# A change to a kernel

A Trainium2 kernel in raw Bass. Each change is traced through the code before it is run; then its result is given, and at the end why.

## The inputs

From the reference program:

~~~python
D_MODEL = 1024
BATCH = 1
SEQ = 256
DEPTH = 2
MEM_LEN = 256
HEAD_DIM = 64
LRU_WIDTH = 256
LRU_BLOCKS = 4
LRU_BLOCK = LRU_WIDTH // LRU_BLOCKS
CONV_WIDTH = 4
LRU_C = 8.0
FOX_HEADS = 8
FOX_WIDTH = FOX_HEADS * HEAD_DIM
RET_HEADS = 4
RET_WIDTH = RET_HEADS * HEAD_DIM
MIX_WIDTH = LRU_WIDTH + FOX_WIDTH + RET_WIDTH
SPLIT_SIZES = (LRU_WIDTH, LRU_WIDTH, FOX_WIDTH, FOX_WIDTH, FOX_WIDTH, FOX_HEADS, RET_WIDTH, RET_WIDTH, RET_WIDTH, RET_WIDTH)
IN_WIDTH = sum(SPLIT_SIZES)
CROSS_HEADS = 4
CROSS_HEAD_DIM = D_MODEL // CROSS_HEADS
D_FF = ((8 * D_MODEL + 3 * 256 - 1) // (3 * 256)) * 256
Q_BLOCK = 128
RET_CHUNK = 128
ROPE_THETA = 10000.0
EPS = 1e-6
NSA_HEADS = 8
NSA_KV_HEADS = 2
CMP_LEN = 32
CMP_STRIDE = 16
CMP_HIDDEN = 256
SLC_LEN = 64
SLC_TOPN = 16
NSA_WINDOW = 512
FORCE_SCORE = 1e4
SB_HEADS = 4
SWA_HEADS = 4
SWA_KV_HEADS = 2
SWA_WINDOW = 128
NUM_BUCKETS = 32
MAX_DISTANCE = 128
N_BIAS_HEADS = NSA_HEADS + SWA_HEADS
D_FF_2 = 2816
NORM_EPS = 1e-6
def setup_inputs(seed=0):
    out = dict(first_inputs(seed))
    for name, value in second_inputs(seed + 1).items():
        if name != "x":
            out[name + "_2"] = value
    return out
def setup_inputs(seed=0):
    import zlib
    import numpy as np
    out = dict(_drawn_inputs(seed))
    spreads = {}
    factors = {'post_mix_g': 2.709,
     'b_rg': 8.0,
     'b_ig': 8.0,
     'pre_cross_g': 3.152,
     'post_cross_g': 2.76,
     'pre_ffn_g': 2.673,
     'post_ffn_g': 3.909,
     'ffn1_norm_2': 8.0,
     'mix_norm_2': 8.0,
     'nsa_q_norm_2': 8.0,
     'nsa_k_norm_2': 8.0,
     'nsa_cmp_k_w1_2': 2.901,
     'nsa_cmp_k_w2_2': 2.865,
     'swa_q_norm_2': 8.0,
     'swa_k_norm_2': 8.0,
     'swa_sinks_2': 42.338,
     'ffn2_norm_2': 8.0}
    for name, (base, spread) in spreads.items():
        noise = np.random.default_rng([zlib.crc32(name.encode()), seed]).standard_normal(out[name].shape)
        drawn = base * np.exp(spread * noise) if base else spread * noise
        out[name] = __import__('jax').numpy.asarray(drawn.astype(out[name].dtype))
    for name, factor in factors.items():
        out[name] = (out[name] * factor).astype(out[name].dtype)
    return out
~~~

## The kernel

This version passes the check below. Parts that the changes do not touch are left out, as marked.

~~~python
from contextlib import ExitStack, contextmanager
import numpy as np
import concourse.bass as bass
from concourse import mybir
F32 = mybir.dt.float32
F32R = mybir.dt.float32r
I32 = mybir.dt.int32
ACT = mybir.ActivationFunctionType
ALU = mybir.AluOpType
AX = mybir.AxisListType
P = 128
D = 1024
KT = D // P
S = 256
ST = S // P
DEPTH = 2
HD = 64
EPS = 1e-6
FF = 2816
FT = FF // P
BIG = -8e30
LOWEST = -3e38
COLS = 256
SLOT = KT * COLS
HK = KT // 2
RING = 4
N_CMP = (S - 32) // 16 + 1
# ... lines 28 to 33 left out
    at, out = 0, {}
# ... lines 35 to 38 left out
SM1, SM1_W = columns(pre_mix=KT, post_mix=KT, pre_cross=KT, post_cross=KT, pre_ffn=KT, post_ffn=KT,
                     conv_w=8, conv_b=2, b_rg=2, b_ig=2, lam=2, fox_b=1, w_rg=256, w_ig=256)
# ... lines 41 to 45 left out
class Counter:
    def __init__(self, loops, name, step=1):
        self.loops, self.name, self.step = loops, name, step
        self.sem = loops.nc.alloc_semaphore(name)
        self.done = 0
        loops.counters.append(self)
    def did(self, instruction):
        instruction.then_inc(self.sem, self.step)
        self.done += self.step
        return self.at(self.done)
    def at(self, value):
        return Mark(self, value, tuple(self.loops.open))
    def now(self):
        return self.at(self.done)
class Mark:
    def __init__(self, counter, value, loops):
        self.counter, self.value, self.loops = counter, value, loops
    def number(self):
        out = self.value
        for loop in self.loops:
# ... lines 66 to 76 left out
    def keep(self, label, mark):
        self.found["keep " + label] = mark.value - self.start[mark.counter.name]
        self.kept[label] = mark.counter
    def last(self, label, counter):
        off = self.known.get("keep " + label, 0)
        return counter.at(self.start[counter.name] + off - self.adds(counter.name))
# ... lines 83 to 87 left out
    def run(self, rounds, engines=mybir.ALL_ENGINES):
        loop = Loop(self.n, self.known)
        self.n += 1
        for c in self.counters:
            loop.start[c.name] = c.done
        for e in self.engines:
            e.passed.clear()
            e.settle()
        with self.nc.Fori(0, rounds, engines=engines) as i:
            loop.i = i
            self.open.append(loop)
            yield loop
            self.open.pop()
        for e in self.engines:
            e.passed.clear()
        for c in self.counters:
            add = c.done - loop.start.get(c.name, 0)
            loop.found[c.name] = add
            c.done = loop.start.get(c.name, 0) + rounds * add
        if self.final:
            assert loop.found == loop.known, f"loop {loop.key} adds otherwise than counted"
        else:
            loop.known.update(loop.found)
class Engine:
    def __init__(self, loops, eng, name):
        self.eng, self.counter, self.passed = eng, Counter(loops, "steps_" + name), {}
        self.settled = loops.nc.alloc_semaphore("settled_" + name)
        loops.engines.append(self)
    def wait(self, *marks):
        for m in marks:
            if m is None:
                continue
            if isinstance(m, (list, tuple)):
                self.wait(*m)
                continue
            key = (m.counter.name, m.loops)
            if m.value <= self.passed.get(key, 0):
                continue
            self.passed[key] = m.value
            self.eng.wait_ge(m.counter.sem, m.number())
    def did(self, instruction):
        return self.counter.did(instruction)
    def settle(self):
        self.eng.sem_inc(self.settled)
    def now(self):
        return self.counter.now()
def build(nc, A, known, final):
    L = Loops(nc, known, final)
    pe, act, dve, pool = (Engine(L, e, n) for e, n in (
        (nc.tensor, "pe"), (nc.scalar, "act"), (nc.vector, "dve"), (nc.gpsimd, "pool")))
    T, AC, V, G = nc.tensor, nc.scalar, nc.vector, nc.gpsimd
    def sb(name, shape, dt=F32):
        return nc.alloc_sbuf_tensor(name, shape, dt)[tuple(slice(None) for _ in shape)]
    def sb_at(name, shape, dt, offset):
        return nc.alloc_sbuf_tensor_at(name, shape, dt, offset=offset)[tuple(slice(None) for _ in shape)]
# ... lines 143 to 145 left out
    proj = sb_at("proj", [P, 13, 2, COLS], F32, base)
    gates = sb_at("gates", [P, 24, S], F32, base + 13 * 2048)
    hid_hi = sb_at("hid_hi", [P, FT, S], F32R, base)
    hid_lo = sb_at("hid_lo", [P, FT, S], F32R, base + FT * 1024)
    lru_at = [base + 13 * 2048 + n * 2048 for n in range(8)]
    xc, lru_r, lru_i, lru_a, lru_t, lru_u, lru_h, lru_g = (
        sb_at(f"lru{n}", [P, 2, S], F32, at) for n, at in enumerate(lru_at))
    mem_hi = sb_at("mem_hi", [P, KT, S], F32R, base + 13 * 2048 + 24 * 1024)
    mem_lo = sb_at("mem_lo", [P, KT, S], F32R, base + 13 * 2048 + 24 * 1024 + 8192)
    table = sb_at("table", [P, 12, S], F32, base + 13 * 2048 + 24 * 1024)
    raw = [sb(f"raw{r}", [P, HK, COLS]) for r in range(RING)]
    w_hi = [sb(f"w_hi{r}", [P, HK, COLS], F32R) for r in range(RING)]
    w_lo = [sb(f"w_lo{r}", [P, HK, COLS], F32R) for r in range(RING)]
    x = sb("x", [P, KT, S])
    xn = sb("xn", [P, KT, S])
    xn_hi, xn_lo = sb("xn_hi", [P, KT, S], F32R), sb("xn_lo", [P, KT, S], F32R)
    y_hi, y_lo = sb("y_hi", [P, KT, S], F32R), sb("y_lo", [P, KT, S], F32R)
    sq = sb("sq", [P, KT, S])
    con = sb("con", [P, CON_W])
    ones = sb("ones", [P, P])
# ... lines 166 to 171 stand in the diff
    stat = sb("stat", [P, 8, 32])
    f8 = act_t[0:8]
    tbl34 = sb("tbl34", [34, 12])
    avg = sb("avg", [P, P])
    eps_t = sb("eps_t", [P, 2])
    kv_c = sb("kv_c", [P, 16 + 2 * HD])
    rows_8 = sb_at("rows_8", [8, 8 * P], F32, base + 45056)
# ... lines 179 to 184 stand in the diff
    acc = [two(bank[i]) for i in range(2, 6)]
    misc = [two(bank[6]), two(bank[7])]
# ... lines 187 to 189 left out
    used = Counter(L, "halves_used")
    hi_done, lo_done = Counter(L, "halves_hi"), Counter(L, "halves_lo")
# ... lines 192 to 197 left out
    with nc.Fori(1, 2 * N_SLOTS // RING, engines=[mybir.EngineType.SP]) as i:
        for r in range(RING):
            nc.sync.wait_ge(lo_done.sem, i * RING + (r - RING + 1))
            load(i * RING + r, r)
    def split():
        for _ in range(2):
            m = hi_done.done
            r = m % RING
            loaded[r].done += 16
            free = used.at(m - RING + 1) if m >= RING else None
            act.wait(loaded[r].now(), free)
            hi = hi_done.did(AC.activation(w_hi[r], raw[r], ACT.Copy))
            dve.wait(hi, free)
            lo_done.did(V.tensor_tensor(w_lo[r], raw[r], w_hi[r].bitcast(F32), ALU.subtract))
    def halves(ahead=True):
# ... lines 213 to 216 left out
        for half in range(2):
            m = used.done
            pe.wait(lo_done.at(m + 1))
            yield half, m % RING
            assert used.done == m + 1
    def products(out, lhs, rhs, first):
        for j, (a, b) in enumerate([(lhs[0], rhs[0]), (lhs[0], rhs[1]), (lhs[1], rhs[0])]):
            m = T.matmul(out, a, b, start=first and j == 0, stop=True, skip_group_check=True)
# ... lines 225 to 232 stand in the diff
                                 [t[:, half * HK + k, :] for t in (hi, lo)], half == 0 and k == 0 and ct == cts[0])
            got = used.did(m)
        return got
    def slot_rows(out, hi, lo, ahead=True):
        for half, r in halves(ahead):
            for rt in range(ST):
                for k in range(HK):
                    m = products(out[:, rt, :], [t[:, half * HK + k, rt * P:(rt + 1) * P] for t in (hi, lo)],
                                 tile(r, k, slice(0, COLS)), half == 0 and k == 0 and rt == 0)
            got = used.did(m)
        return got
# ... lines 244 to 247 left out
    x_in = got_x.did(G.dma_start(x, A["x"]))
    got_mem = Counter(L, "got_mem", 16)
    mem_in = got_mem.did(G.dma_start(xn, A["mem"]))
# ... lines 251 to 266 left out
    for h in range(12):
        pe.wait(vec_out.get(h - 2))
        m = pe.did(T.matmul(bank[h % 2][:, 0:VEC], bcast[:, h, :], onehot, start=True, stop=True))
        dve.wait(m)
# ... lines 271 to 365 stand in the diff
    mem_g = c("mem_g")
# ... lines 367 to 385 stand in the diff
    C3 = float(TWO_PI - C1 - C2)
# ... lines 387 to 393 left out
    for out, quarter in ((sin, 0.0), (cos, 0.25)):
# ... lines 395 to 406 left out
        m = dve.did(V.tensor_scalar(red, red, -float(np.float32(3.1415925)), None, ALU.max))
# ... lines 408 to 413 stand in the diff
    def slot_of(t, n):
        return t[:, bass.ds(n, 1), :, :].rearrange("p o a s -> p (o a) s")
# ... lines 416 to 418 left out
    with L.run(DEPTH) as layer:
        l = layer.i
        sm = lambda name: small[:, SM1[name]]
        pool.wait(pe.now(), act.now(), dve.now())
        small_in = got_small.did(G.dma_start(small[:, 0:SM1_W], A["small1"][bass.ds(l, 1)].rearrange("o p c -> (o p) c")))
# ... lines 424 to 450 stand in the diff
        a = act.did(AC.activation(f8[:, 1, :], f8[:, 1, :], ACT.Ln, bias=one[0:8]))
# ... lines 452 to 454 left out
        m = dve.did(V.tensor_tensor_scan(f8[:, 1, :], ones_row, f8[:, 0, :], 0.0, ALU.mult, ALU.add))
# ... lines 456 to 469 stand in the diff
            w = lambda n: small[:, SM1["conv_w"].start + 2 * n + ct:SM1["conv_w"].start + 2 * n + ct + 1]
# ... lines 471 to 478 left out
        for dst, name in ((misc[0], "w_rg"), (misc[1], "w_ig")):
            for ct in range(2):
                m = T.matmul(dst[:, ct, :], sm(name)[:, ct * P:(ct + 1) * P], xc[:, ct, :], start=True, stop=True)
        gated = pe.did(m)
        act.wait(gated)
        for dst, src, b in ((lru_r, misc[0], "b_rg"), (lru_i, misc[1], "b_ig")):
# ... lines 485 to 499 left out
        for ct in range(2):
# ... lines 501 to 514 left out
        for ct in range(2):
            m = dve.did(V.tensor_tensor_scan(lru_h[:, ct, :], lru_a[:, ct, :], lru_u[:, ct, :], 0.0, ALU.mult, ALU.add))
# ... lines 517 to 522 stand in the diff
            pe.wait(read.get(h - 2))
# ... lines 524 to 529 left out
        def fox_scores(h):
            q, k = proj[head_rows(h), h // 4, (h // 2) % 2, :], proj[head_rows(h), 2 + h // 4, (h // 2) % 2, :]
            out = acc[h % 2].rearrange("p a s -> p (a s)")
            pe.wait(scored.get(h - 2))
# ... lines 534 to 536 left out
        def fox_softmax(h, ready):
# ... lines 538 to 540 left out
            dve.wait(ready, transposed.get(h - 2))
# ... lines 542 to 558 left out
        def causal_transpose(n, lg, dst_bank, dst, ready, free):
            pe.wait(ready, free)
# ... lines 561 to 587 left out
        for n, src in enumerate((rq, rk)):
# ... lines 589 to 593 left out
            dve.wait(act.now())
# ... lines 595 to 599 left out
        read = {}
        for h in range(4):
            q, k = lru_a[head_rows(h), h // 2, :], lru_t[head_rows(h), h // 2, :]
            b = acc[h % 2].rearrange("p a s -> p (a s)")
            pe.wait(read.get(h - 2))
            T.matmul(b[:, 0:S], k[:, 0:P], q[:, :], start=True, stop=True)
            m = pe.did(T.matmul(b[:, S:S + P], k[:, P:S], q[:, P:S], start=True, stop=True))
            dve.wait(m, read.get(("v", h - 2)))
# ... lines 608 to 610 left out
            pe.wait(read[h])
# ... lines 612 to 614 left out
        act.wait(read[("v", 3)])
# ... lines 616 to 628 left out
        m = dve.did(V.tensor_tensor(yr, yr, rinv, ALU.mult))
# ... lines 630 to 644 stand in the diff
            pe.wait(act.now())
        scored, transposed, valued, ysplit, probs, pTs = {}, {}, {}, {}, {}, {}
        for n in range(4 + 2):
            if n < 4:
                h = n
                pe.wait(scored.get(h - 2))
# ... lines 651 to 656 left out
                dve.wait(m, scored.get(h - 2))
# ... lines 658 to 660 left out
                act.wait(m, transposed.get(h - 2))
# ... lines 662 to 672 left out
            if 1 <= n < 5:
                h = n - 1
                pe.wait(probs[h], pTs.get(h - 1))
# ... lines 676 to 680 left out
                act.wait(transposed[h], valued.get(h - 2))
                pTs[h] = act.did(AC.activation(probT[h % 2][:, 0, :], bank[4 + h % 2], ACT.Copy))
            if n >= 2:
                h = n - 2
                pe.wait(pTs[h], ysplit.get(h - 2))
# ... lines 686 to 688 left out
                                     probT[h % 2][:, 0, kt * S:(kt + 1) * S], start=kt == 0, stop=kt == 1)
# ... lines 690 to 699 stand in the diff
    got_table.did(G.dma_start(table[:, 0:11, :], by_row[:, 0:11 * VEC].rearrange("p (h v) -> p h v", v=VEC)[:, :, 0:S]))
    table_in = got_table.did(G.dma_start(table[:, 11, :], by_row[:, 11 * VEC:11 * VEC + S]))
    got_y2 = x_ready
    with L.run(DEPTH) as layer:
        l = layer.i
        sm = lambda name: small[:, SM2[name]]
        pool.wait(pe.now(), act.now(), dve.now())
        small_in = got_small.did(G.dma_start(small[:, 0:SM2_W], A["small2"][bass.ds(l, 1)].rearrange("o p c -> (o p) c")))
# ... lines 708 to 739 stand in the diff
                    a = [t[:, half * HK + k, :] for t in (hi, lo)]
                    products(out[:, 0, :], tile(r, k, slice(0, P)), a, half == 0 and k == 0)
                    for rt in range(ST):
                        mm = products(out[:, 1, rt * P:(rt + 1) * P], [t[:, rt * P:(rt + 1) * P] for t in a],
                                      tile(r, k, slice(P, 2 * P)), False)
                got = used.did(mm)
            return got
        norm_n = [0]
        root_read = [None, None]
        def squares(tiles, ready):
            n, w = norm_n[0], tiles.shape[1]
            norm_n[0] += 1
            dst = sq[:, 2 * (n % 4):2 * (n % 4) + w, :]
            act.wait(ready, squares_read.get(n - 4))
            return n, act.did(AC.activation(dst, tiles, ACT.Square))
        squares_read, roots_read = {}, {}
        def head_norm(tiles, gain, squared):
# ... lines 757 to 759 left out
            pe.wait(m, roots_read.get(n - 2))
# ... lines 761 to 796 left out
        def cmp_hidden(which, part):
            pe.wait(parts[which], parts.get(("hid", 0)))
# ... lines 799 to 810 left out
        def cmp_out(which):
            w2 = small[:, SM2["w2v" if which else "w2k"]].rearrange("p (t d) -> p t d", t=2)
            pe.wait(parts[("hid", which)])
            for g in range(2):
                for t in range(2):
# ... lines 816 to 818 left out
                    else:
                        mm = T.matmul(misc[1][0:N_CMP, 0, g * HD:(g + 1) * HD], h, w2[:, t, :], start=t == 0, stop=t == 1)
# ... lines 821 to 826 left out
        def cmp_k_norm(ready):
# ... lines 828 to 831 left out
            dve.wait(m)
# ... lines 833 to 839 stand in the diff
        head_norm(proj[:, 0, :, :], sm("nsa_q"), s0)
# ... lines 841 to 844 left out
        project(6)
# ... lines 846 to 852 stand in the diff
        cmp_hidden(1, 0)
        project(8, slot_rows)
        head_norm(proj[:, 7, 0:1, :], sm("swa_k"), s4)
# ... lines 856 to 872 stand in the diff
            pe.wait(free[n % 2])
            pending.append((n, slot_T(dense[n % 2], xn_hi, xn_lo)))
# ... lines 875 to 882 stand in the diff
            e.wait(pe.now(), act.now(), dve.now())
        def nsa_scores(h):
# ... lines 885 to 887 left out
            pe.wait(scored.get(h - 1))
            for b in range(2):
                k, out = proj[pr, 2, b, :], bank[2 + b]
                T.matmul(out[:, 0:S], q[:, P:S], k, start=True, stop=True)
                mm = T.matmul(out[:, S:S + P], q[:, 0:P], k[:, 0:P], start=True, stop=True)
# ... lines 893 to 898 left out
        def nsa_exps(h, ready):
            lg = logit[h % 2]
            s6 = stat[:, 0:4, 8 * (h % 2):8 * (h % 2) + 6]
            dve.wait(ready, transposed.get(h - 2))
# ... lines 903 to 914 left out
        def nsa_weights(h, ready):
            lg = logit[h % 2]
            s6 = stat[:, 0:4, 8 * (h % 2):8 * (h % 2) + 6]
            dve.wait(ready, gate_ready)
# ... lines 919 to 969 left out
        scored, transposed, valued, ysplit, pTs, read = {}, {}, {}, {}, {}, {}
# ... lines 971 to 1048 left out
        def sb_sums(h, ready):
            ab = bank[5]
            pe.wait(ready, read.get(("a", h - 1)))
# ... lines 1052 to 1060 left out
            act.wait(m, read.get(("v", h - 2)))
            read[("w", h)] = act.did(AC.activation(probT[1][:, h % 2, 0:384], zt, ACT.Exp))
        def sb_values(h):
            o = bank[7]
            pe.wait(read[("w", h)], read.get(("y", h // 2 - 1)))
# ... lines 1066 to 1069 left out
        for n in range(4 + 2):
# ... lines 1071 to 1081 left out
                sb_sums(n, sp)
            if n >= 2:
# ... lines 1084 to 1089 stand in the diff
        up_banks = [dense[0], dense[1], acc[0]]
        with L.run(2) as loop:
            for half in range(2):
                b = loop.i * 4 + half * 2
                before = loop.last("merged1", dve.counter) if half == 0 else low
                pe.wait(before)
                for part, r in halves():
                    for k in range(HK):
                        n = 0 if part == 0 else 1 + k // 2
                        for ct in range(2):
                            mm = products(up_banks[n][:, ct, :], tile(r, k, slice(ct * P, (ct + 1) * P)),
# ... lines 1101 to 1103 left out
                act.wait(gates_read if half else loop.last("gates_read1", dve.counter))
# ... lines 1105 to 1107 left out
                dve.wait(got, before, sg)
# ... lines 1109 to 1117 left out
                hh = act.did(AC.activation(xn_hi[:, bass.ds(b, 2), :], t3[0], ACT.Copy))
                dve.wait(hh)
                low = dve.did(V.tensor_tensor(xn_lo[:, bass.ds(b, 2), :], t3[0],
                                              xn_hi[:, bass.ds(b, 2), :].bitcast(F32), ALU.subtract))
                if half:
# ... lines 1123 to 1132 stand in the diff
    pool.wait(out_done)
# ... lines 1134 to 1155 left out
    half = HD // 2
# ... lines 1157 to 1169 left out
def lay_out(a):
# ... lines 1171 to 1177 left out
    at = [0]
    def put(block):
        for half in range(2):
# ... lines 1181 to 1185 left out
    def ffn(gate, up, down):
        for c in range(0, FF, COLS):
            put(pair(gate[:, c:c + COLS]))
            put(pair(up[:, c:c + COLS]))
        for j in range(FT // 2):
            put(pair(down[2 * j * P:2 * (j + 1) * P]))
# ... lines 1192 to 1211 left out
        for name, src in (("conv_b", "conv_b"), ("b_rg", "b_rg"), ("b_ig", "b_ig"), ("lam", "lru_lambda")):
# ... lines 1213 to 1221 left out
        (nq, nkc, nvc, nks, nvs, nkw, nvw, ngate, sq, sk, sv, wq, wk, wv, bgate) = np.split(w, np.cumsum(
            [512, 128, 128, 128, 128, 128, 128, 24, 256, 256, 256, 256, 128, 128, 3072])[:-1], axis=1)
# ... lines 1224 to 1240 left out
        up = np.concatenate([a["w_up_nsa_2"][l][by_group8], a["w_up_sb_2"][l], a["w_up_swa_2"][l][by_group4]], 0)
# ... lines 1242 to 1245 left out
        for name, src in (("ffn1", "ffn1_norm_2"), ("mix", "mix_norm_2"), ("ffn2", "ffn2_norm_2")):
            s[:, SM2[name]] = cols(a[src][l])
        for name, src in (("nsa_q", "nsa_q_norm_2"), ("nsa_k", "nsa_k_norm_2"), ("swa_q", "swa_q_norm_2"),
                          ("swa_k", "swa_k_norm_2")):
# ... lines 1250 to 1252 left out
        for name, src in (("w2k", "nsa_cmp_k_w2_2"), ("w2v", "nsa_cmp_v_w2_2")):
# ... lines 1254 to 1258 left out
    bias = np.zeros((34, 12), np.float32)
    bias[0:32] = a["rel_bias_2"]
    bias[32] = BIG / 8
    bias[33, 8:] = BIG / 8
    return {
        "stream": stream, "x": feature_major(a["x"]), "mem": feature_major(a["mem"]),
# ... lines 1265 to 1270 stand in the diff
    for n in ("x", "mem"):
# ... lines 1272 to 1277 stand in the diff
    from concourse.bass_utils import run_bass_kernel_spmd
# ... lines 1279 to 1286 left out
~~~

## The check

Each version is built for the chip and then run in the instruction-level simulator with its race detector on. The run must end, and the outputs must be finite and agree with the reference within bounds. A version can fail by a data race, a semaphore race, a deadlock, NaN or inf, wrong values, a read of memory that it has not written, or a refusal by the build. The simulator fills memory that was never written with NaN and refuses most reads of bytes that still belong to an earlier tile.

## Change 1, to the kernel above

~~~diff
--- before.py
+++ after.py
@@ -166,6 +166,7 @@
     ones_row = sb("ones_row", [8, S])
     small = sb("small", [P, max(SM1_W, SM2_W)])
     root, rinv = sb("root", [P, 2, S]), sb("rinv", [P, 2, S])
+    scale, scale_col = sb("scale", [P, S]), sb("scale_col", [P, 4])
     act_t = sb("act_t", [P, 2, S])
     logit = [sb(f"logit{i}", [P, 2, 512]) for i in range(2)]
     probT = [sb(f"probT{i}", [P, 2, 512]) for i in range(2)]
@@ -179,6 +180,7 @@
     cos, sin = (sb_at(n, [P, S], F32, base + 45056 + 4096 + at) for n, at in (("cos", 0), ("sin", 1024)))
     onehot = sb_at("onehot", [34, VEC], F32, lru_at[3])
     c_late, c_early = xn, sq.rearrange("p a s -> p (a s)")[:, 0:8 * P].rearrange("p (h s) -> p h s", h=8)
+    print("left", nc.sbuf_bytes_remaining)
     bank = [nc.alloc_psum_tensor(f"bank{i}", [P, 512], F32)[:, :] for i in range(8)]
     two = lambda b: b.rearrange("p (a s) -> p a s", a=2)
     dense = [two(bank[0]), two(bank[1])]
@@ -225,8 +227,10 @@
         return m
     def tile(r, k, cols):
         return [t[r][:, k, cols] for t in (w_hi, w_lo)]
-    def slot_T(out, hi, lo, ahead=True, cts=(0, 1)):
+    def slot_T(out, hi, lo, ahead=True, cts=(0, 1), fed=None):
         for half, r in halves(ahead):
+            if fed:
+                pe.wait(fed[2 * half:2 * half + 2])
             for ct in cts:
                 for k in range(HK):
                     m = products(out[:, ct, :], tile(r, k, slice(ct * P, (ct + 1) * P)),
@@ -271,95 +275,159 @@
         vec_out[h] = dve.did(V.tensor_copy(vec_sb[:, h, :], bank[h % 2][:, 0:VEC]))
     pool.wait(vec_out[11])
     skew_out = wrote_vec.did(G.dma_start(A["skew"].rearrange("(p h v) -> p h v", h=12, v=VEC), vec_sb))
-    def mean_square(src_of, n_src, out, after, also=None):
-        sums = None
-        for b in range(n_src):
-            act.wait(after[b])
-            s = act.did(AC.activation(sq[:, 2 * b:2 * b + 2, :], src_of(b), ACT.Square))
-            pe.wait(s)
-            for k in (2 * b, 2 * b + 1):
-                sums = T.matmul(out, avg, sq[:, k, :], start=k == 0, stop=k == KT - 1)
-        return pe.did(sums)
-    def inverse_root(src, w, ready):
-        act.wait(ready)
-        m = act.did(AC.activation(root_f[:, 0:w], src, ACT.Sqrt, bias=eps))
-        dve.wait(m)
-        return dve.did(V.reciprocal(rinv_f[:, 0:w], root_f[:, 0:w]))
     root_f = root.rearrange("p a s -> p (a s)")
     rinv_f = rinv.rearrange("p a s -> p (a s)")
     pool.did(G.memset(eps_t[:, 0:1], EPS))
     eps_set = pool.did(G.memset(eps_t[:, 1:2], 1.0))
     eps, one = eps_t[:, 0:1], eps_t[:, 1:2]
-    def norm_in(src, gain, hi, lo, src_ready, free):
-        ms = mean_square(lambda b: src[:, 2 * b:2 * b + 2, :], 4, misc[0][:, 0, :], [src_ready] * 4)
-        r = inverse_root(misc[0][:, 0, :], S, ms)
-        dve.wait(free, r)
+    scale_2 = scale.unsqueeze(1).broadcast_to([P, 2, S])
+    def pair_of(b):
+        return slice(2 * b, 2 * b + 2)
+    def load_sqrt():
+        act.did(AC.activation(scale_col[:, 2:3], eps, ACT.Sqrt))
+    def sum_squares(src_of, after, adder):
+        for b in range(4):
+            act.wait(after[b])
+            m = act.did(AC.activation(sq[:, pair_of(b), :], src_of(b), ACT.Square))
+            if b:
+                adder.wait(m)
+                m = adder.did(adder.eng.tensor_tensor(sq[:, 0:2, :], sq[:, 0:2, :], sq[:, pair_of(b), :], ALU.add))
+                adder.wait(m)
+        return m
+    def mean_square(summed, out):
+        pe.wait(summed)
+        for k in range(2):
+            m = T.matmul(out, avg, sq[:, k, :], start=k == 0, stop=k == 1)
+        return pe.did(m)
+    def inverse_root(src, w, ready, bias=eps):
+        act.wait(ready)
+        m = act.did(AC.activation(root_f[:, 0:w], src, ACT.Sqrt, bias=bias))
+        dve.wait(m)
+        return dve.did(V.reciprocal(rinv_f[:, 0:w], root_f[:, 0:w]))
+    def norm_in(gain, hi, lo, update, free):
+        load_sqrt()
+        updated, his, marks = [], [], []
         act.wait(free)
-        marks = []
-        for b in range(4):
+        dve.wait(free)
+        for b in range(5):
+            if b < 4:
+                updated.append(update(b))
+                act.wait(updated[b])
+                for k in (2 * b, 2 * b + 1):
+                    m = act.did(AC.activation(hi[:, k, :], x[:, k, :], ACT.Copy, scale=gain[:, k:k + 1]))
+                his.append(m)
+            if b:
+                dve.wait(his[b - 1])
+                for k in (2 * b - 2, 2 * b - 1):
+                    m = dve.did(V.scalar_tensor_tensor(lo[:, k, :], x[:, k, :], gain[:, k:k + 1],
+                                                       hi[:, k, :].bitcast(F32), ALU.mult, ALU.subtract))
+                marks.append(m)
+        return marks, sum_squares(lambda b: x[:, pair_of(b), :], updated, pool)
+    def norm_scale(summed, by_rows=False):
+        m = mean_square(summed, misc[0][:, 0, :])
+        if by_rows:
+            for rt in range(ST):
+                for k in range(2):
+                    mm = T.matmul(misc[1][:, 0, rt:rt + 1], sq[:, k, rt * P:(rt + 1) * P], avg[:, 0:1],
+                                  start=k == 0, stop=k == 1)
+            m = pe.did(mm)
+        act.wait(m)
+        m = act.did(AC.activation(root[:, 0, :], misc[0][:, 0, :], ACT.Sqrt, bias=eps))
+        if by_rows:
+            m = act.did(AC.activation(scale_col[:, 2:4], misc[1][:, 0, 0:2], ACT.Sqrt, bias=eps))
+        dve.wait(m)
+        m = dve.did(V.reciprocal(scale, root[:, 0, :]))
+        if by_rows:
+            m = dve.did(V.reciprocal(scale_col[:, 0:2], scale_col[:, 2:4]))
+        return m
+    def norm_add(gain, ready, scaled=False):
+        load_sqrt()
+        if scaled:
+            m = dve.did(V.scalar_tensor_tensor(root[:, 1, :], root[:, 0, :], EPS, root[:, 0, :], ALU.mult, ALU.mult))
+        ms = mean_square(sum_squares(lambda b: acc[b], ready, dve), misc[0][:, 0, :])
+        if scaled:
+            dve.wait(m, ms)
+            m = dve.did(V.tensor_tensor(root[:, 1, :], misc[0][:, 0, :], root[:, 1, :], ALU.add))
+            r = inverse_root(root[:, 1, :], S, m, 0.0)
+        else:
+            r = inverse_root(misc[0][:, 0, :], S, ms)
+        def update(b):
+            dve.wait(r)
             for k in (2 * b, 2 * b + 1):
-                n = dve.did(V.scalar_tensor_tensor(xn[:, k, :], src[:, k, :], gain[:, k:k + 1], rinv[:, 0, :],
-                                                   ALU.mult, ALU.mult))
-            pair = slice(2 * b, 2 * b + 2)
-            act.wait(n)
-            h = act.did(AC.activation(hi[:, pair, :], xn[:, pair, :], ACT.Copy))
-            dve.wait(h)
-            marks.append(dve.did(V.tensor_tensor(lo[:, pair, :], xn[:, pair, :], hi[:, pair, :].bitcast(F32),
-                                                 ALU.subtract)))
-        return marks[-1]
-    def norm_add(gain, ready):
-        ms = mean_square(lambda b: acc[b], 4, misc[0][:, 0, :], ready)
-        r = inverse_root(misc[0][:, 0, :], S, ms)
-        dve.wait(r)
-        for k in range(KT):
-            n = dve.did(V.scalar_tensor_tensor(sq[:, k, :], acc[k // 2][:, k % 2, :], gain[:, k:k + 1],
-                                               rinv[:, 0, :], ALU.mult, ALU.mult))
-        dve.wait(n)
-        return dve.did(V.tensor_tensor(x, x, sq, ALU.add))
+                n = dve.did(V.scalar_tensor_tensor(sq[:, k, :], acc[b][:, k % 2, :], gain[:, k:k + 1],
+                                                   rinv[:, 0, :], ALU.mult, ALU.mult))
+            dve.wait(n)
+            return dve.did(V.tensor_tensor(x[:, pair_of(b), :], x[:, pair_of(b), :], sq[:, pair_of(b), :], ALU.add))
+        return update
     def split_out(hi, lo, psum, ready):
         act.wait(ready)
         h = act.did(AC.activation(hi, psum, ACT.Copy))
         dve.wait(h)
         return dve.did(V.tensor_tensor(lo, psum, hi.bitcast(F32), ALU.subtract))
-    def ffn(hi, lo, ready, last_ahead):
-        pe.wait(ready)
-        act.wait(pe.now(), dve.now(), act.now())
-        dve.wait(pe.now(), act.now())
-        pe.wait(act.now(), dve.now())
-        with L.run(FF // COLS) as loop:
-            j = loop.i
-            pe.wait(loop.last("silu", act.counter))
-            up_free = loop.last("up", dve.counter)
-            gate = slot_T(dense[0], hi, lo)
-            act.wait(gate, up_free)
-            silu = act.did(AC.activation(act_t, dense[0], ACT.Silu))
-            loop.keep("silu", silu)
-            pe.wait(up_free)
-            up = slot_T(dense[1], hi, lo)
-            dve.wait(up, silu)
+    def ffn(gain, update, last_ahead):
+        before = [pe.now(), act.now(), dve.now()]
+        fed, summed = norm_in(gain, xn_hi, xn_lo, update, pe.now())
+        act.wait(before)
+        dve.wait(before)
+        pe.wait(before)
+        def gate(fed=None):
+            return slot_T(dense[0], xn_hi, xn_lo, fed=fed)
+        def silu(got):
+            dve.wait(got, dve.now())
+            g = dve.did(V.tensor_tensor(act_t, dense[0], scale_2, ALU.mult))
+            act.wait(g)
+            return g, act.did(AC.activation(act_t, act_t, ACT.Silu))
+        def hidden(j, got, gated):
+            at = bass.ds(j * 2, 2)
+            dve.wait(got, gated)
             h = dve.did(V.tensor_tensor(act_t, act_t, dense[1], ALU.mult))
             act.wait(h)
-            hh = act.did(AC.activation(hid_hi[:, bass.ds(j * 2, 2), :], act_t, ACT.Copy))
+            hh = act.did(AC.activation(hid_hi[:, at, :], act_t, ACT.Copy))
             dve.wait(hh)
-            low = dve.did(V.tensor_tensor(hid_lo[:, bass.ds(j * 2, 2), :], act_t,
-                                          hid_hi[:, bass.ds(j * 2, 2), :].bitcast(F32), ALU.subtract))
-            loop.keep("up", low)
+            dve.did(V.tensor_tensor(hid_lo[:, at, :], act_t, hid_hi[:, at, :].bitcast(F32), ALU.subtract))
+            return h
+        got = gate(fed)
+        dve.wait(norm_scale(summed))
+        read0, gated = silu(got)
+        with L.run(FF // COLS - 1) as loop:
+            pe.wait(loop.last("up read", dve.counter))
+            up = slot_T(dense[1], xn_hi, xn_lo)
+            loop.keep("up read", hidden(loop.i, up, loop.last("gated", act.counter)))
+            pe.wait(loop.last("gate read", dve.counter))
+            read0, gated = silu(gate())
+            loop.keep("gate read", read0)
+            loop.keep("gated", gated)
+        pe.wait(dve.now(), act.now())
+        hidden(FF // COLS - 1, slot_T(dense[1], xn_hi, xn_lo), act.now())
         pe.wait(dve.now(), act.now())
         def down(j, start, ahead=True):
             for k, r in halves(ahead):
                 for ct in range(KT):
-                    w = [t[r].rearrange("p k c -> p (k c)")[:, ct * P:(ct + 1) * P] for t in (w_hi, w_lo)]
-                    h = [t[:, bass.ds(j * 2 + k, 1), :].rearrange("p o s -> p (o s)") for t in (hid_hi, hid_lo)]
-                    m = products(acc[ct // 2][:, ct % 2, :], w, h, start and k == 0 and ct % 2 == 0)
-                got = used.did(m)
-            return got
+                    m = down_tile(j, k, r, ct, start)
+                used.did(m)
+        def down_tile(j, k, r, ct, start=False):
+            w = [t[r].rearrange("p k c -> p (k c)")[:, ct * P:(ct + 1) * P] for t in (w_hi, w_lo)]
+            h = [t[:, bass.ds(j * 2 + k, 1), :].rearrange("p o s -> p (o s)") for t in (hid_hi, hid_lo)]
+            return products(acc[ct // 2][:, ct % 2, :], w, h, start and k == 0 and ct % 2 == 0)
         n = FT // 2
         down(0, True)
         with L.run((n - 3) // 2) as loop:
             down(loop.i * 2 + 1, False)
             down(loop.i * 2 + 2, False)
         down(n - 2, False)
-        return [down(n - 1, False, last_ahead)] * 4
+        if last_ahead:
+            split()
+        m = used.done
+        pe.wait(lo_done.at(m + 2))
+        complete = []
+        for ct in range(KT):
+            for k in range(2):
+                mm = down_tile(n - 1, k, (m + k) % RING, ct)
+                if ct == KT - 1:
+                    used.did(mm)
+            if ct % 2:
+                complete.append(used.now() if ct == KT - 1 else pe.did(mm))
+        return complete
     def out_projection(hi, lo, ready, first_free):
         pe.wait(ready, first_free)
         return [slot_T(acc[b], hi, lo) for b in range(4)]
@@ -367,19 +435,18 @@
     act.wait(mem_in, eps_set, con_in)
     dve.wait(con_in)
     pe.wait(avg_set)
-    ms = mean_square(lambda b: xn[:, 2 * b:2 * b + 2, :], 4, misc[0][:, 0, :], [mem_in] * 4)
+    ms = mean_square(sum_squares(lambda b: xn[:, pair_of(b), :], [mem_in] * 4, dve), misc[0][:, 0, :])
     r = inverse_root(misc[0][:, 0, :], S, ms)
     dve.wait(r, mem_in)
     for b in range(4):
         for k in (2 * b, 2 * b + 1):
             n = dve.did(V.scalar_tensor_tensor(xn[:, k, :], xn[:, k, :], mem_g[:, k:k + 1], rinv[:, 0, :],
                                                ALU.mult, ALU.mult))
-        pair = slice(2 * b, 2 * b + 2)
         act.wait(n)
-        h = act.did(AC.activation(mem_hi[:, pair, :], xn[:, pair, :], ACT.Copy))
+        h = act.did(AC.activation(mem_hi[:, pair_of(b), :], xn[:, pair_of(b), :], ACT.Copy))
         dve.wait(h)
-        mem_ready = dve.did(V.tensor_tensor(mem_lo[:, pair, :], xn[:, pair, :], mem_hi[:, pair, :].bitcast(F32),
-                                            ALU.subtract))
+        mem_ready = dve.did(V.tensor_tensor(mem_lo[:, pair_of(b), :], xn[:, pair_of(b), :],
+                                            mem_hi[:, pair_of(b), :].bitcast(F32), ALU.subtract))
     TWO_PI = 2 * np.pi
     C1 = 6.28125
     C2 = float((np.array([TWO_PI - C1], np.float32).view(np.uint32) & np.uint32(0xfffff000)).view(np.float32)[0])
@@ -408,6 +475,21 @@
         act.wait(m)
         trig = act.did(AC.activation(out, red, ACT.Sin))
         dve.wait(trig)
+    def tap(name, ap, ready):
+        if name in A:
+            pool.wait(ready)
+            t = Counter(L, "tap_" + name, 16)
+            m = t.did(G.dma_start(A[name], ap))
+            for e in (pe, act, dve, pool):
+                e.wait(m)
+    def out_T(dst, r, got):
+        dve.wait(got)
+        return dve.did(V.tensor_tensor(dst, dense[r], scale_2, ALU.mult))
+    def out_rows(dst, r, got):
+        act.wait(got)
+        for rt in range(ST):
+            m = act.did(AC.activation(dst[:, rt, :], dense[r][:, rt, :], ACT.Copy, scale=scale_col[:, rt:rt + 1]))
+        return m
     def causal_values(out, v_of, pT, first=True, last=True):
         T.matmul(out, v_of(0), pT[:, 0:S], start=first, stop=False, skip_group_check=True)
         return T.matmul(out[:, P:S], v_of(1), pT[:, S:S + P], start=False, stop=last, skip_group_check=True)
@@ -424,27 +506,28 @@
         for e in (dve, act, pe):
             e.wait(small_in, pe.now(), act.now(), dve.now(), pool.now())
         split()
-        ready = norm_in(x, sm("pre_mix"), xn_hi, xn_lo, x_in, None)
-        pe.wait(ready)
-        with L.run(4) as loop:
+        free = {0: dve.now(), 1: dve.now()}
+        fed, summed = norm_in(sm("pre_mix"), xn_hi, xn_lo, lambda b: x_in, None)
+        got = [slot_T(dense[0], xn_hi, xn_lo, fed=fed)]
+        dve.wait(norm_scale(summed, True))
+        got.append(slot_T(dense[1], xn_hi, xn_lo))
+        for r in range(2):
+            out_T(proj[:, r, :, :], r, got[r])
+        with L.run(3) as loop:
             for r in range(2):
-                pe.wait(loop.last(f"out{r}", act.counter))
-                got = slot_T(dense[r], xn_hi, xn_lo)
-                act.wait(got)
-                loop.keep(f"out{r}", act.did(AC.activation(slot_of(proj, loop.i * 2 + r), dense[r], ACT.Copy)))
-        pe.wait(act.now())
-        got = slot_T(dense[0], xn_hi, xn_lo)
-        act.wait(got)
-        ly_done = act.did(AC.activation(proj[:, 8, :, :], dense[0], ACT.Copy))
+                pe.wait(loop.last(f"out{r}", dve.counter))
+                loop.keep(f"out{r}", out_T(slot_of(proj, loop.i * 2 + (2 + r)), r, slot_T(dense[r], xn_hi, xn_lo)))
+        pe.wait(dve.now())
+        ly_done = out_T(proj[:, 8, :, :], 0, slot_T(dense[0], xn_hi, xn_lo))
         forget = slot_T(dense[1], xn_hi, xn_lo, cts=(0,))
         pe.wait(ly_done)
-        got = slot_rows(dense[0], xn_hi, xn_lo)
-        act.wait(got)
-        v0_done = act.did(AC.activation(proj[:, 10, :, :], dense[0], ACT.Copy))
+        v0_done = out_rows(proj[:, 10, :, :], 0, slot_rows(dense[0], xn_hi, xn_lo))
         dve.wait(forget)
-        z = dve.did(V.tensor_scalar(f8[:, 0, :], dense[1][0:8, 0, :], small[0:8, SM1["fox_b"]], 0.0, ALU.add, ALU.min))
-        act.wait(forget, z)
-        a = act.did(AC.activation(f8[:, 1, :], dense[1][0:8, 0, :], ACT.Abs, bias=small[0:8, SM1["fox_b"]]))
+        z = dve.did(V.tensor_tensor(f8[:, 0, :], dense[1][0:8, 0, :], scale[0:8, :], ALU.mult))
+        act.wait(z)
+        a = act.did(AC.activation(f8[:, 1, :], f8[:, 0, :], ACT.Abs, bias=small[0:8, SM1["fox_b"]]))
+        dve.wait(z, a)
+        z = dve.did(V.tensor_scalar(f8[:, 0, :], f8[:, 0, :], small[0:8, SM1["fox_b"]], 0.0, ALU.add, ALU.min))
         act.wait(a)
         a = act.did(AC.activation(f8[:, 1, :], f8[:, 1, :], ACT.Exp, scale=-1.0))
         act.wait(a)
@@ -456,14 +539,11 @@
         dve.wait(m)
         c_ready = dve.did(V.tensor_scalar(f8[:, 1, :], f8[:, 1, :], 8.0, None, ALU.mult))
         pe.wait(c_ready)
-        got = slot_rows(dense[1], xn_hi, xn_lo)
-        act.wait(got)
-        v1_done = act.did(AC.activation(proj[:, 11, :, :], dense[1], ACT.Copy))
+        v1_done = out_rows(proj[:, 11, :, :], 1, slot_rows(dense[1], xn_hi, xn_lo))
         pe.wait(v0_done)
-        got = slot_rows(dense[0], xn_hi, xn_lo)
-        act.wait(got)
-        rv_done = act.did(AC.activation(proj[:, 12, :, :], dense[0], ACT.Copy))
+        rv_done = out_rows(proj[:, 12, :, :], 0, slot_rows(dense[0], xn_hi, xn_lo))
         pe.wait(v1_done, rv_done)
+        tap("t_proj", proj[:, 0:9, :, :], rv_done)
         lx, ly = proj[:, 7, :, :], proj[:, 8, :, :]
         dve.wait(ly_done)
         for ct in range(2):
@@ -517,6 +597,7 @@
         dve.wait(m, g)
         m = dve.did(V.tensor_tensor(lru_h, lru_h, lru_g, ALU.mult))
         split_out(y_hi[:, 0:2, :], y_lo[:, 0:2, :], lru_h, m)
+        tap("t_lru", lru_h, m)
         pe.wait(c_ready)
         read = {}
         for h in range(8):
@@ -630,15 +711,23 @@
         dve.wait(m, sg)
         m = dve.did(V.tensor_tensor(yr, yr, lru_g, ALU.mult))
         ret_done = split_out(y_hi[:, 6:8, :], y_lo[:, 6:8, :], yr, m)
+        tap("t_y", y_hi.bitcast(F32), ret_done)
         got = out_projection(y_hi, y_lo, ret_done, None)
-        x_ready = norm_add(sm("post_mix"), got)
-        ready = norm_in(x, sm("pre_cross"), xn_hi, xn_lo, x_ready, None)
-        pe.wait(ready, mem_ready)
-        for form, first, hi, lo in ((slot_T, 0, xn_hi, xn_lo), (slot_T, 4, mem_hi, mem_lo), (slot_rows, 8, mem_hi, mem_lo)):
+        update = norm_add(sm("post_mix"), got)
+        fed, summed = norm_in(sm("pre_cross"), xn_hi, xn_lo, update, None)
+        for n in range(4):
+            pe.wait(free.get(n))
+            got = slot_T(dense[n % 2], xn_hi, xn_lo, fed=fed if n == 0 else None)
+            if n == 0:
+                dve.wait(norm_scale(summed))
+            free[n + 2] = out_T(proj[:, n, :, :], n % 2, got)
+        pe.wait(free[4], free[5], mem_ready)
+        act.wait(free[5])
+        for form, first in ((slot_T, 4), (slot_rows, 8)):
             with L.run(2) as loop:
                 for r in range(2):
                     pe.wait(loop.last(f"out{r}", act.counter))
-                    got = form(dense[r], hi, lo)
+                    got = form(dense[r], mem_hi, mem_lo)
                     act.wait(got)
                     loop.keep(f"out{r}", act.did(AC.activation(slot_of(proj, loop.i * 2 + (r + first)),
                                                                dense[r], ACT.Copy)))
@@ -690,10 +779,11 @@
                 valued[h] = pe.did(m)
                 ysplit[h] = split_out(y_hi[:, 2 * h:2 * h + 2, :], y_lo[:, 2 * h:2 * h + 2, :], misc[h % 2], valued[h])
         got = out_projection(y_hi, y_lo, ysplit[3], None)
-        x_ready = norm_add(sm("post_cross"), got)
-        ready = norm_in(x, sm("pre_ffn"), xn_hi, xn_lo, x_ready, None)
-        got = ffn(xn_hi, xn_lo, ready, False)
-        x_ready = norm_add(sm("post_ffn"), got)
+        got = ffn(sm("pre_ffn"), norm_add(sm("post_cross"), got), False)
+        update = norm_add(sm("post_ffn"), got, True)
+        for b in range(4):
+            x_ready = update(b)
+        tap("t_x3", x, x_ready)
     got_table = Counter(L, "got_table", 16)
     pool.wait(skew_out, pe.now())
     by_row = A["skew"][P - 1:P - 1 + P * (12 * VEC - 1)].rearrange("(p v) -> p v", v=12 * VEC - 1)
@@ -708,32 +798,30 @@
         for e in (dve, act, pe):
             e.wait(small_in, pe.now(), act.now(), dve.now(), pool.now(), table_in)
         split()
-        def half_ffn(gain, x_ready, last_ahead):
-            ready = norm_in(x, gain, xn_hi, xn_lo, x_ready, None)
-            got = ffn(xn_hi, xn_lo, ready, last_ahead)
-            dve.wait(got)
-            for b in range(4):
-                m = dve.did(V.scalar_tensor_tensor(x[:, 2 * b:2 * b + 2, :], acc[b], 0.5, x[:, 2 * b:2 * b + 2, :],
-                                                   ALU.mult, ALU.add))
-            return m
-        x_ready = half_ffn(sm("ffn1"), None, True)
-        ready = norm_in(x, sm("mix"), xn_hi, xn_lo, x_ready, pe.now())
-        pe.wait(ready, act.now(), dve.now())
-        act.wait(pe.now(), dve.now())
-        with L.run(2) as loop:
-            for r in range(2):
-                pe.wait(loop.last(f"out{r}", act.counter))
-                got = slot_T(dense[r], xn_hi, xn_lo)
-                act.wait(got)
-                loop.keep(f"out{r}", act.did(AC.activation(slot_of(proj, loop.i * 2 + r), dense[r], ACT.Copy)))
-        free = {0: act.now(), 1: act.now()}
-        slots_out = {}
+        wg = sm("w_gate").rearrange("p (k n) -> p k n", k=KT)
+        wg_ready = dve.did(V.tensor_tensor(wg, wg, sm("mix").unsqueeze(2).broadcast_to([P, KT, 24]), ALU.mult))
+        def half_ffn(gain, update, last_ahead):
+            got = ffn(gain, update, last_ahead)
+            def add(b):
+                dve.wait(got[b])
+                m = dve.did(V.scalar_tensor_tensor(sq[:, pair_of(b), :], acc[b], 0.5, scale_2, ALU.mult, ALU.mult))
+                dve.wait(m)
+                return dve.did(V.tensor_tensor(x[:, pair_of(b), :], x[:, pair_of(b), :], sq[:, pair_of(b), :], ALU.add))
+            return add
+        update = half_ffn(sm("ffn1"), lambda b: None, True)
+        fed, summed = norm_in(sm("mix"), xn_hi, xn_lo, update, pe.now())
+        free, slots_out = {0: None, 1: None}, {}
         def project(slot, form=slot_T):
             r = slot % 2
             pe.wait(free[r])
-            got = form(dense[r], xn_hi, xn_lo)
-            act.wait(got)
-            slots_out[slot] = free[r] = act.did(AC.activation(proj[:, slot, :, :], dense[r], ACT.Copy))
+            out = out_T if form is slot_T else out_rows
+            slots_out[slot] = free[r] = out(proj[:, slot, :, :], r, form(dense[r], xn_hi, xn_lo))
+        got = slot_T(dense[0], xn_hi, xn_lo, fed=fed)
+        act.wait(got)
+        dve.wait(norm_scale(summed, True), got)
+        slots_out[0] = free[0] = out_T(proj[:, 0, :, :], 0, got)
+        for n in range(1, 4):
+            project(n)
         def swa_kv(out, hi, lo):
             for half, r in halves():
                 for k in range(HK):
@@ -833,7 +921,7 @@
             m = dve.did(V.reciprocal(k_root, k_root))
             dve.wait(m)
             return dve.did(V.scalar_tensor_tensor(kc, kc, sm("nsa_k"), k_root, ALU.mult, ALU.mult))
-        m = act.now()
+        m = slots_out[3]
         cmp_blocks(0, m)
         s0, s1, s2 = (squares(proj[:, n, :, :], m) for n in range(3))
         project(4)
@@ -846,7 +934,15 @@
         head_norm(proj[:, 2, :, :], sm("nsa_k"), s2)
         cmp_hidden(0, 1)
         s3 = squares(proj[:, 6, :, :], slots_out[6])
-        project(7, swa_kv)
+        pe.wait(free[1])
+        got = swa_kv(dense[1], xn_hi, xn_lo)
+        dve.wait(got)
+        k7 = dve.did(V.tensor_tensor(proj[:, 7, 0, :], dense[1][:, 0, :], scale, ALU.mult))
+        act.wait(got, k7)
+        for rt in range(ST):
+            m = act.did(AC.activation(proj[:, 7, 1, rt * P:(rt + 1) * P], dense[1][:, 1, rt * P:(rt + 1) * P], ACT.Copy,
+                                      scale=scale_col[:, rt:rt + 1]))
+        slots_out[7] = free[1] = m
         s4 = squares(proj[:, 7, 0:1, :], slots_out[7])
         head_norm(proj[:, 6, :, :], sm("swa_q"), s3)
         k_in = cmp_out(0)
@@ -856,17 +952,19 @@
         cmp_k_norm(k_in)
         cmp_hidden(1, 1)
         gate24 = stat[:, 4:6, 0:24]
-        wg = sm("w_gate").rearrange("p (k n) -> p k n", k=KT)
+        pe.wait(wg_ready)
         pe.wait(roots_read[4])
         for rt in range(2):
             for k in range(KT):
-                mm = T.matmul(bank[4][:, rt * 24:(rt + 1) * 24], xn[:, k, rt * P:(rt + 1) * P], wg[:, k, :],
+                mm = T.matmul(bank[4][:, rt * 24:(rt + 1) * 24], x[:, k, rt * P:(rt + 1) * P], wg[:, k, :],
                               start=k == 0, stop=k == KT - 1)
         gate_in = pe.did(mm)
         project(9, slot_rows)
         cmp_out(1)
         act.wait(gate_in)
-        gate_ready = act.did(AC.activation(gate24, bank[4][:, 0:48].rearrange("p (r n) -> p r n", r=2), ACT.Sigmoid))
+        for rt in range(ST):
+            gate_ready = act.did(AC.activation(gate24[:, rt, :], bank[4][:, rt * 24:(rt + 1) * 24], ACT.Sigmoid,
+                                               scale=scale_col[:, rt:rt + 1]))
         pending = []
         def gate_slot(n):
             read_gate_slot()
@@ -875,8 +973,7 @@
         def read_gate_slot():
             if pending:
                 n, got = pending.pop()
-                act.wait(got)
-                free[n % 2] = act.did(AC.activation(gates[:, 2 * n:2 * n + 2, :], dense[n % 2], ACT.Copy))
+                free[n % 2] = out_T(gates[:, 2 * n:2 * n + 2, :], n % 2, got)
         CL, CE = slice(384, 384 + N_CMP), slice(384 + N_CMP, 384 + N_CMP + N_CMP0)
         scored, transposed, valued, ysplit, pTs = {}, {}, {}, {}, {}
         for e in (pe, act, dve):
@@ -1084,6 +1181,7 @@
                 swa_values(n - 2)
         read_gate_slot()
         sb_done = [ysplit[3], read[("y", 1)]]
+        tap("u_y", y_hi.bitcast(F32), sb_done)
         pe.wait(sb_done, act.now(), dve.now())
         for e in (act, dve):
             e.wait(pe.now(), act.now(), dve.now())
@@ -1123,10 +1221,12 @@
                     loop.keep("merged1", low)
                     loop.keep("gates_read1", gates_read)
         got = out_projection(xn_hi, xn_lo, [dve.now(), act.now()], None)
+        def add(b):
+            dve.wait(got[b])
+            return dve.did(V.tensor_tensor(x[:, pair_of(b), :], x[:, pair_of(b), :], acc[b], ALU.add))
+        update = half_ffn(sm("ffn2"), add, False)
         for b in range(4):
-            dve.wait(got[b])
-            m = dve.did(V.tensor_tensor(x[:, 2 * b:2 * b + 2, :], x[:, 2 * b:2 * b + 2, :], acc[b], ALU.add))
-        x_ready = half_ffn(sm("ffn2"), m, False)
+            update(b)
     pool.wait(dve.now())
     stored = Counter(L, "stored", 16)
     out_done = stored.did(G.dma_start(A["out"], x))
@@ -1265,6 +1365,7 @@
         "positions": np.ascontiguousarray(np.broadcast_to(a["positions"].reshape(1, S), (P, S))),
         "rel_bias": bias, "con": con, "early": early, "small1": small1, "small2": small2,
     }
+TAPS = {}
 def program(nc, arrays, known, final):
     A = {n: nc.dram_tensor("in_" + n, a.shape, mybir.dt.from_np(a.dtype), kind="ExternalInput").ap()
          for n, a in arrays.items()}
@@ -1272,6 +1373,8 @@
         A[n] = A[n].rearrange("p (k s) -> p k s", k=KT)
     A["out"] = nc.dram_tensor("out", (P, KT, S), F32, kind="ExternalOutput").ap()
     A["skew"] = nc.dram_tensor("skew", (P * 12 * VEC,), F32, kind="Internal").ap()
+    for n, shape in TAPS.items():
+        A[n] = nc.dram_tensor(n, shape, F32, kind="ExternalOutput").ap()
     build(nc, A, known, final)
 def kernel(**inputs):
     import concourse.bacc as bacc
~~~

### Trace

1. Hunks in the diff's order.
- Allocations: `scale` [P,256] and `scale_col` [P,4], 1040 bytes per partition; a `print` of the bytes left.
- `slot_T` gets `fed`, two marks per half.
- Norm helpers: gain goes into `xn_hi`/`xn_lo` without the root; `sq[:, 0:2]` collects squares on Pool or DVE; PE reads it into `misc[0]` and `misc[1]`; `scale`, `root` and `scale_col` hold the results. `norm_add` returns `update(b)`.
- `ffn`: peeled first gate and last up, `act_t`, `dense`, `hid_hi`/`hid_lo`; last down slot tile by tile, four marks.
- Memory norm uses `pair_of`; `tap`, `out_T` and `out_rows` are new.
- Layer 1: `out_T` into `proj`, `f8` scaled, cross loop unrolled, `post_ffn` with `scaled=True`.
- Layer 2: `wg` times the mix gain; `half_ffn` takes an update; `project`, the slot 7 outputs, gate24 and `gates` are scaled.
- The end of layer 2 passes `add` as update to ffn2. `TAPS` is empty.

2. Names and operands. `eps` is bound before `def inverse_root(..., bias=eps)`. Pool's new `tensor_tensor` touches only `sq` in SBUF. `out_T` reads one PSUM and one SBUF input, legal for VectorE. With `TAPS = {}` every `tap` does nothing. The SBUF total cannot be formed from the printed lines, and the growth is about 1 KiB.

3. Is `fed` long enough? In `norm_in`, b = 1..4 append four marks. Half 0 takes marks 0 and 1 (k-tiles 0..3), half 1 takes 2 and 3. Each mark is a dve step after the matching `his`, so both hi and lo are covered.

4. Sum of squares. For b = 1 Pool waits on act's square 1, which is later than square 0, then adds and waits on its own mark. b = 2 and 3 repeat that. PE waits on the last Pool mark. The dve writes of `sq` in `update` come before the `updated[b]` marks that act waits on. In `norm_add`, `update` waits on `r`, which follows act's Sqrt, which follows PE's reading of `sq`. These accesses are ordered.

5. `scale_col`. `load_sqrt` writes column 2. In `norm_scale(…, True)` act waits on PE, which waited on Pool, which waited on later act steps. `out_rows` waits only on `got`, but `pe.wait(ly_done)` precedes the row product and `ly_done` is a dve step after the reciprocal, so column 0 is written first. Slot 7 waits on `k7`, also dve.

6. Algebra of the deferred scale. The hidden value is silu(s·g)·u with u unscaled. In layer 1 the post norm needs a/sqrt(mean a² + eps/s²); `root[:, 0, :]` is 1/s, and `EPS * root * root` is added to the mean with bias 0.0. Layer 2 multiplies `acc[b]` by 0.5 and `scale_2`. gate24 uses `x`, gain-folded `wg`, and `scale_col` per row. The values agree.

7. The ffn loop has 10 trips. Prologue: the last dve step is `g`, the last act step is the Silu. In a trip dve steps are h, lo, g (3) and act steps are hh, Silu (2). "gate read" on trip 0 gives start+3−3 = start, which is `g`; "gated" gives start+2−2, the Silu. "up read" gives start+1−3, already past, and harmless since nothing has read `dense[1]` in this call. Trip 5 waits for trip 4's marks in the same way. The last hidden call uses j = 10, tiles 20 and 21 of 22.

8. Last down slot. For ct = 0..7 both halves are multiplied, and `used.did` fires twice at ct = 7. Marks for ct = 1, 3, 5 are `pe.did`, and the last is `used.now()`. Bank `acc[0]` is complete at its mark, and later tiles write other banks. The body of `halves` is left out, so its `split` order cannot be checked in full.

9. Which reads does `free` cover when `norm_in` overwrites `xn_hi`? `ffn` passes `pe.now()`. `Engine.now` returns the `steps_pe` counter. `slot_T` ends in `got = used.did(m)`, which increments `halves_used` and not `steps_pe`. So `pe.now()` does not cover products marked only by `used` after the last `steps_pe` increment.

10. Apply this call by call.
- pre_ffn: `out_projection` read `y_hi`, and the `xn_hi` readers came earlier on PE. `norm_add` waits for all four `got` marks through its squares. Closed.
- pre_cross: the same.
- mix: the updates wait on `complete[b]`, whose matmuls follow the ffn's readings of `xn_hi`, and PE matmuls complete in program order. Closed.
- ffn2: `got = out_projection(xn_hi, xn_lo, ...)` reads all eight k-tiles of `xn_hi` and `xn_lo` for each of b = 0, 1, 2, 3.

11. Follow ffn2. Let `used` be U before the output projection. `got[0]` is U+2, `got[1]` U+4, `got[2]` U+6, `got[3]` U+8. `norm_in` runs `update(0)`: `dve.wait(got[0])`, then adds into x tiles 0 and 1. Act does `act.wait(updated[0])` and then writes `hi[:, 0, :]`, that is `xn_hi[:, 0, :]`. Its only PE condition is `used` ≥ U+2.

12. Meanwhile PE goes on to `slot_T(acc[1], xn_hi, xn_lo)`, whose first half reads `xn_hi[:, 0, :]`, and does so again for `acc[2]` and `acc[3]`. Could something else hold act back? `act.wait(free)` is a `steps_pe` value from before these products. `act.wait(before)` has the same value for PE and is issued after `norm_in`. The act part of `split` for the projection slots waits only for ring slots about RING halves back: for the last half m = U+7, or up to U+9 with one slot ahead, `used.at(m - RING + 1)` is U+4 to U+6, never U+8.

13. Even in the most favourable case, the halves of `acc[3]` (U+6 to U+8) are unordered with act's write at b = 0. The dve write of `xn_lo[:, 0, :]` waits on `his[0]` and has no wait on `got[3]` either. At b = 1, `update(1)` waits on `got[1]` alone, and `xn_hi[:, 2, :]` is exposed in the same way. The removed form passed x_ready after all four adds, hence after `got[3]`. That order is gone, and nothing replaces it. Both engines touch the same SBUF bytes, one reading and one writing.

14. Remaining places. Cross marks: `free[2]` to `free[5]` follow the four `out_T` calls, and `pe.wait(free[4], free[5], mem_ready)` precedes the memory products. `wg_ready` is waited on before the gate product. No cycle of waits was seen.

15. Weighing: the write of `xn_hi` and `xn_lo` in ffn2's `norm_in` against the output projection's reads is unordered on every schedule, from the first trip of the second depth loop. It could also spoil values, but the race detector should meet the access first. The forecast is a data race.

Verdict before the run: it fails with a data race (chance of passing: 6 in 100).

### Result

The version failed with a data race.

~~~text
RaceCondition: Single-core race (core 0)
WRITE(xn_hi) without proper synchronization with prior op READ(xn_hi) which is PE instruction #10067, but this WRITE is only synchronized with PE instructions through #10052.
Prior Instruction I-10553 :  PE Matmult out=[dt.float32@bank5_set+256:[[512, 128], [1, 256]]] in=[dt.float32r@xn_hi_set:[[2048, 128], [1, 256]], dt.float32r@w_lo0_set+128:[[1024, 128], [1, 128]]] start_tensor_calc=False stop_tensor_calc=True tile_size=(128, 128) tile_position=(0, 0) 
Current Instruction I-10597 : ACT Activation wait:S[steps_dve]>=R[Activation_tmp_10594] out=[dt.float32r@xn_hi_set:[[2048, 128], [1, 256]]] in=[dt.float32@x_set:[[2048, 128], [1, 256]], 0, dt.float32@small_set+16:[[577, 128], [1, 1]], 0] func=ActivationFunctionType.Copy  update:S[steps_act]++1
~~~

## Trying a fix

Steps 9 to 13 found it: PE #10067 writes `bank5`, which is `acc[3]`, reading `xn_hi` tile 0, while I-10597 is ordered only through PE #10052. The `pe.now()` passed in `ffn` must be joined by `used.now()`, holding both `xn_hi` and `xn_lo` writers.

~~~diff
--- before.py
+++ after.py
@@ -367,5 +367,5 @@
     def ffn(gain, update, last_ahead):
         before = [pe.now(), act.now(), dve.now()]
-        fed, summed = norm_in(gain, xn_hi, xn_lo, update, pe.now())
+        fed, summed = norm_in(gain, xn_hi, xn_lo, update, [pe.now(), used.now()])
         act.wait(before)
         dve.wait(before)
~~~

At ffn2 `used.now()` equals `got[3]`, so `act.wait(free)` and `dve.wait(free)` put every write of `xn_hi` and `xn_lo` after all projection reads. The splits feeding those products are already issued ahead of the waits, so no cycle should arise. No memory or step count changes. The remaining risk is a fault in ffn2 or in the second depth trip, which the stopped run never reached; most of that code shares forms that already ran. Chance of passing: 87 in 100.

The patched version passed the check.

The run confirms that the added mark closes the race and that no further fault follows in the check; the patched version was not run on a chip. The patch cures the fault, with the adds in ffn2's `update(0)` to `update(2)` held behind all four projections too, an overlap given up. At the other calls of `ffn` the mark adds nothing needed.

The forecast's "a fault in ffn2 or in the second depth trip, which the stopped run never reached" is partly false: the run stopped inside ffn2's `norm_in`.

## Why change 1 failed

A wait protects a buffer only if its mark is ordered after the buffer's last read, by that reader's own counter or by a later step that follows the read. `slot_T` marks its reads with `used.did(m)` at the end of each half, and the `pe.now()` passed in `ffn` is a value of another counter from before the projections. Before the change the overwrites were safe by way of `x_ready`, a mark after the last of the four adds.

The Trainium skill's architecture overview calls unsynchronised access by independent engines a real hazard, so a chip could feed `acc[3]` overwritten activations.

The trace in hindsight. The forecast before the first run was right. Steps 9 to 13 decided it: `pe.now()` misses products marked by `used` after the last `steps_pe` increment, and ffn2 is the call where that matters.

Step 11 is false in "Its only PE condition is `used` ≥ U+2": earlier waits of act inside `split` already order it further. Step 12's upper value, `used.at(m - RING + 1)` with m = U+9, is U+6. The message's gap of 15 PE instructions fits that, as the reported read is the 15th matmul of its half (12 + 3).

Step 12 rested on the left-out body of `halves` for how far `split` runs ahead; the gap makes one slot ahead likely. Step 8's doubt about `split` order in the last down slot stays open in the printed lines, though the patched version keeps that code and passed. The `xn_lo` overwrite of step 13 was not reported; the same `free` covers it.

To carry over. When one "all done" mark is split into per-bank marks so that a consumer starts early, check every buffer it overwrites against the last reader of all banks. Check too that the wait meant to cover that reader is for a mark ordered after its read: here `used.now()` is, and the value of `steps_pe` is not.
